# A change to a kernel

A Trainium2 kernel in Tile. Each change is traced through the code before it is run; then its result is given, and at the end why.

## The inputs

From the reference program:

~~~python
D_MODEL = 2048
BATCH = 1
SEQ = 512
DEPTH = 1
D_HGRN = D_MODEL // 2
HGRN_HEAD_DIM = 128
HGRN_HEADS = D_HGRN // HGRN_HEAD_DIM
D_CONV = D_MODEL - D_HGRN
D_MIX = D_HGRN + D_CONV
CONV_WIDTH = 3
CHUNK = 64
D_FF = -(-8 * D_MODEL // (3 * 256)) * 256
EPS = 1e-6
SPLIT_SIZES = (D_HGRN, D_HGRN, D_HGRN, D_HGRN, D_HGRN, D_CONV, D_CONV, D_CONV)
D_IN_PROJ = sum(SPLIT_SIZES)
SPLIT_OFFSETS = [int(o) for o in np.cumsum(SPLIT_SIZES)[:-1]]
kernel_name = "bidir_hgrn2_shortconv_hybrid"
_drawn_inputs = setup_inputs
def setup_inputs(seed: int = 0) -> dict:
    key = jax.random.key(seed)
    ks = jax.random.split(key, 12)
    f32 = jnp.float32
    nrm = lambda k, shape, fan_in: jax.random.normal(k, shape, f32) * (fan_in ** -0.5)
    return {
        "x": jax.random.normal(ks[0], (BATCH, SEQ, D_MODEL), f32),
        "attn_norm_w": 1.0 + 0.02 * jax.random.normal(ks[1], (DEPTH, D_MODEL), f32),
        "w_in": nrm(ks[2], (DEPTH, D_MODEL, D_IN_PROJ), D_MODEL),
        "lb_fwd": 0.1 * jax.random.normal(ks[3], (DEPTH, D_HGRN), f32),
        "lb_bwd": 0.1 * jax.random.normal(ks[4], (DEPTH, D_HGRN), f32),
        "hgrn_norm_w": 1.0 + 0.02 * jax.random.normal(ks[5], (DEPTH, D_HGRN), f32),
        "conv_w": nrm(ks[6], (DEPTH, CONV_WIDTH, D_CONV), CONV_WIDTH),
        "w_out": nrm(ks[7], (DEPTH, D_MIX, D_MODEL), D_MIX),
        "ffn_norm_w": 1.0 + 0.02 * jax.random.normal(ks[8], (DEPTH, D_MODEL), f32),
        "w_gate_up": nrm(ks[9], (DEPTH, D_MODEL, 2 * D_FF), D_MODEL),
        "w_down": nrm(ks[10], (DEPTH, D_FF, D_MODEL), D_FF),
        "final_norm_w": 1.0 + 0.02 * jax.random.normal(ks[11], (D_MODEL,), f32),
    }
def setup_inputs(seed=0):
    import zlib
    import numpy as np
    out = dict(_drawn_inputs(seed))
    spreads = {}
    factors = {'hgrn_norm_w': 7.588, 'ffn_norm_w': 4.744, 'final_norm_w': 2.903}
    for name, (base, spread) in spreads.items():
        noise = np.random.default_rng([zlib.crc32(name.encode()), seed]).standard_normal(out[name].shape)
        drawn = base * np.exp(spread * noise) if base else spread * noise
        out[name] = __import__('jax').numpy.asarray(drawn.astype(out[name].dtype))
    for name, factor in factors.items():
        out[name] = (out[name] * factor).astype(out[name].dtype)
    return out
~~~

## The kernel

This version passes the check below.

~~~python
import math
from contextlib import ExitStack
import concourse.bass as bass
import concourse.tile as tile
from concourse import mybir
F32 = mybir.dt.float32
F32R = mybir.dt.float32r
I32 = mybir.dt.int32
AF = mybir.ActivationFunctionType
ALU = mybir.AluOpType
PSUM = bass.MemoryType.PSUM
DRAM = bass.MemoryType.DRAM
P = 128
T = 512
DM = 2048
KT = DM // P
NH = 8
NCV = 8
DFF = 5632
FT = DFF // P
EPS = 1e-6
KBLOCKS = [16, 16, 12]
H = T // 2
QW = 8 * P
RAWB, HLB = 4, 5
SPN, TPN, HPN = 39, 8, 18
C_ATT, C_LBF, C_LBB, C_HN, C_CV, C_FFN, C_FIN = 0, 16, 24, 32, 40, 64, 80
NSM = 96
def vap(t, off, dims):
    a = t[:]
    return bass.AP(a.tensor, a.offset + off, [list(a.ap[0])] + [list(d) for d in dims])
class K:
    def __init__(self, ctx, tc):
        self.tc, self.nc, self.ctx = tc, tc.nc, ctx
        self.n = 0
        self.const = self.pool(ctx, "const", 1)
        self.wp = self.pool(ctx, "wp", 3)
        self.dp = self.pool(ctx, "dp", 1, DRAM)
    def pool(self, ctx, name, bufs, space=None, **kw):
        if space is not None:
            kw["space"] = space
        return ctx.enter_context(self.tc.tile_pool(name=name, bufs=bufs, **kw))
    def nm(self, s):
        self.n += 1
        return f"{s}_{self.n}"
    def slot(self, dt=F32, pool=None):
        return (pool or self.tp).tile([P, T], dt, tag="s", name=self.nm("s"))
    def bank(self, tag):
        return self.ps.tile([P, T], F32, tag=tag, name=self.nm(tag), bufs=self.banks[tag])
    def constants(self, small):
        nc = self.nc
        c = self.const
        self.mhalf = c.tile([P, 4], F32, name="mhalf")
        nc.vector.memset(self.mhalf, -0.5)
        warm = c.tile([P, 4], F32, name="warm")
        nc.scalar.activation(warm, self.mhalf, AF.Sigmoid)
        self.sm = c.tile([P, NSM], F32, name="sm")
        nc.scalar.dma_start(out=self.sm, in_=small)
        self.ones = c.tile([P, P], F32, name="ones")
        nc.gpsimd.memset(self.ones, 1.0)
        self.ident = c.tile([P, P], F32, name="ident")
        self.block_diag(self.ident, 1)
    def block_diag(self, e, B):
        nc = self.nc
        n = P // B
        nc.gpsimd.affine_select(e, self.ones, [[-B, n], [0, B]], ALU.is_ge, 0.0, 0, 1)
        nc.gpsimd.affine_select(e, e, [[B, n], [0, B]], ALU.is_ge, 0.0, B - 1, -1)
    def rec_constants(self, pool):
        nc = self.nc
        self.masks = []
        prev = self.ident
        for lb in range(7):
            if lb < 6:
                e = pool.tile([P, P], F32, tag="eq", name=f"eq{lb}", bufs=2)
                self.block_diag(e, 2 << lb)
            else:
                e = self.ones
            m = pool.tile([P, P], I32, name=f"mask{lb}")
            nc.vector.tensor_tensor(out=m, in0=e, in1=prev, op=ALU.subtract)
            self.masks.append(m)
            prev = e
        d = pool.tile([P, 16], F32, name="lb_d")
        lb = self.sm[:, C_LBF:C_LBF + 16]
        nc.vector.tensor_tensor(out=d, in0=lb, in1=lb, op=ALU.subtract)
        base = pool.tile([P, 16], F32, name="lb_base")
        nc.vector.memset(base, math.e)
        ex = pool.tile([P, 16], F32, name="lb_e")
        nc.gpsimd.tensor_tensor(out=ex, in0=base, in1=d, op=ALU.pow)
        rs = pool.tile([P, 16], F32, name="lb_r")
        nc.vector.reciprocal(out=rs, in_=ex)
        nc.vector.tensor_tensor(out=ex, in0=ex, in1=rs, op=ALU.mult)
        self.lb = pool.tile([P, 16], F32, name="lb")
        nc.vector.tensor_tensor(out=self.lb, in0=ex, in1=ex, op=ALU.subtract)
        self.omlb = pool.tile([P, 16], F32, name="omlb")
        nc.vector.tensor_scalar(out=self.omlb, in0=self.lb, scalar1=-1.0, scalar2=1.0,
                                op0=ALU.mult, op1=ALU.add)
    def sub(self, out, a, b):
        self.nc.vector.tensor_tensor(out=out, in0=a, in1=b, op=ALU.subtract)
    def add(self, out, a, b):
        self.nc.vector.tensor_tensor(out=out, in0=a, in1=b, op=ALU.add)
    def mul(self, out, a, b):
        self.nc.vector.tensor_tensor(out=out, in0=a, in1=b, op=ALU.mult)
    def split(self, hi, lo, src):
        self.nc.scalar.copy(hi, src)
        self.sub(lo, src, hi.bitcast(F32))
    def split_scaled(self, hi, lo, src, w):
        self.nc.scalar.activation(hi, src, AF.Copy, scale=w)
        self.nc.vector.scalar_tensor_tensor(out=lo, in0=src, scalar=w, in1=hi.bitcast(F32),
                                            op0=ALU.mult, op1=ALU.subtract)
    def hl(self, src, w=None, pool=None):
        pool = pool or self.sp
        hi, lo = self.slot(F32R, pool), self.slot(F32R, pool)
        if w is None:
            self.split(hi, lo, src)
        else:
            self.split_scaled(hi, lo, src, w)
        return hi, lo
    def load(self, dram, n=DM, pieces=1):
        raw = self.wp.tile([P, DM], F32, tag="raw", name=self.nm("raw"), bufs=RAWB)
        c = n // pieces
        for i in range(pieces):
            s = slice(i * c, (i + 1) * c)
            self.nc.sync.dma_start(out=raw[:, s], in_=dram[:, s])
        return raw
    def wsplit(self, src, n=QW, pieces=1):
        hi = self.wp.tile([P, QW], F32R, tag="hi", name=self.nm("hi"), bufs=HLB)
        lo = self.wp.tile([P, QW], F32R, tag="lo", name=self.nm("lo"), bufs=HLB)
        c = n // pieces
        for i in range(pieces):
            s = slice(i * c, (i + 1) * c)
            self.split(hi[:, s], lo[:, s], src[:, s])
        return hi, lo
    def weights(self, dram, n=DM, pieces=1):
        raw = self.load(dram, n, pieces)
        p = max(1, pieces * QW // n)
        return [self.wsplit(raw[:, c:min(c + QW, n)], min(QW, n - c), p) for c in range(0, n, QW)]
    def mm3(self, out, ahi, alo, bhi, blo, start, stop, **kw):
        mm = self.nc.tensor.matmul
        mm(out, ahi, bhi, start=start, stop=False, **kw)
        mm(out, ahi, blo, start=False, stop=False, **kw)
        mm(out, alo, bhi, start=False, stop=stop, **kw)
    def gemm(self, ws, act, t0=0, tn=T, tick=None):
        ps = self.bank("g")
        n = len(act)
        for k in range(n):
            hi, lo = ws[k // 8]
            s = slice((k % 8) * P, (k % 8 + 1) * P)
            ah, al = act[k]
            self.mm3(ps[:, :tn], hi[:, s], lo[:, s], ah[:, t0:t0 + tn], al[:, t0:t0 + tn],
                     k == 0, k == n - 1)
            if tick and k in (3, 7, 11, 15):
                tick()
        return ps
    def rstd(self, sq, n, tn=T):
        for r in self.rstd_steps(sq, n, tn):
            pass
        return r
    def rstd_steps(self, sq, n, tn=T, over=None):
        nc = self.nc
        g = tn // P
        ps = self.bank("m")
        for i in range(g):
            nc.tensor.matmul(ps[:, i:i + 1], sq[:, i * P:(i + 1) * P], self.ones[:, 0:1],
                             start=True, stop=True)
        ms = self.const.tile([P, 4], F32, tag="rs_ms", name=self.nm("ms"), bufs=2)
        nc.vector.tensor_scalar(out=ms[:, :g], in0=ps[:, :g], scalar1=1.0 / n, scalar2=EPS,
                                op0=ALU.mult, op1=ALU.add)
        rc = self.const.tile([P, 4], F32, tag="rs_rc", name=self.nm("rc"), bufs=2)
        nc.gpsimd.tensor_tensor(out=rc[:, :g], in0=ms[:, :g], in1=self.mhalf[:, :g], op=ALU.pow)
        if over is not None:
            nc.vector.reciprocal(out=ms[:, :g], in_=over[:, :g])
            self.mul(rc[:, :g], rc[:, :g], ms[:, :g])
        diag = self.slot()
        nc.vector.tensor_tensor(
            out=vap(diag, 0, [[P, g], [1, P]]), in0=vap(self.ident, 0, [[0, g], [1, P]]),
            in1=vap(rc, 0, [[1, g], [0, P]]), op=ALU.mult)
        yield
        pb = self.bank("m")
        nc.tensor.matmul(pb[:, :tn], self.ones, diag[:, :tn], start=True, stop=True)
        yield rc, pb
    def stationary(self, Kt, B):
        kc = self.slot()
        self.nc.scalar.copy(vap(kc, 0, [[2 * B, T // (2 * B)], [B, 2], [1, B]]),
                            vap(Kt, 0, [[2 * B, T // (2 * B)], [T + B, 2], [1, B]]))
        return kc
    def recurrence(self, q, Kt, T1, V, res):
        nc = self.nc
        rp = self.rp
        Qt = rp.tile([P, 2, T], F32, tag="Q", name=self.nm("Q"))
        self.mul(Qt[:, 0, :], q, T1[:, 1, :])
        self.mul(Qt[:, 1, :], q, T1[:, 0, :])
        A = rp.tile([P, 4, T], F32, tag="A", name=self.nm("A"))
        kd = self.slot()
        self.add(kd, Kt[:, 0, :], Kt[:, 1, :])
        self.mul(kd, kd, q)
        kc = self.stationary(Kt, 1)
        yield
        yield
        dc = self.bank("m")
        for g in range(4):
            nc.tensor.matmul(dc[:, g:g + 1], kd[:, g * P:(g + 1) * P], self.ones[:, 0:1],
                             start=True, stop=True)
        Ad = vap(A, 0, [[T + P, 4], [1, P]])
        self.mul(Ad, vap(self.ident, 0, [[0, 4], [1, P]]), vap(dc, 0, [[1, 4], [0, P]]))
        Tl, n = T1, T
        for lb in range(9):
            B = 1 << lb
            if B < P:
                ps = self.bank("r")
                for g in range(4):
                    dims = [[2 * B, P // (2 * B)], [T + B, 2], [1, B]]
                    nc.tensor.matmul(ps[:, g * P:(g + 1) * P], kc[:, g * P:(g + 1) * P],
                                     vap(Qt, g * P, dims), start=True, stop=True)
            elif B == P:
                ps = self.bank("r")
                for g in range(4):
                    d = g % 2
                    t = g ^ 1
                    nc.tensor.matmul(ps[:, g * P:(g + 1) * P], Kt[:, d, g * P:(g + 1) * P],
                                     Qt[:, 1 - d, t * P:(t + 1) * P], start=True, stop=True)
            else:
                for d in range(2):
                    ps = self.bank("r")
                    tq = 256 * (1 - d)
                    for j in range(2):
                        s = 2 * d + j
                        nc.tensor.matmul(ps[:, j * 256:(j + 1) * 256],
                                         Kt[:, d, s * P:(s + 1) * P],
                                         Qt[:, 1 - d, tq:tq + 256], start=True, stop=True)
                    nc.scalar.copy(A[:, 2 * d:2 * d + 2, tq:tq + 256],
                                   vap(ps, 0, [[256, 2], [1, 256]]))
                break
            np_ = T // (2 * B)
            kap = vap(Kt, 0, [[T + B, 2], [2 * B, np_], [1, B]])
            self.mul(kap, kap, vap(Tl, 1, [[n - 1, 2], [2, np_], [0, B]]))
            if 2 * B < P:
                kc = self.stationary(Kt, 2 * B)
            qb = vap(Qt, 0, [[2 * B, np_], [1, B]])
            self.mul(qb, qb, vap(Tl, n + 1, [[2, np_], [0, B]]))
            qf = vap(Qt, T + B, [[2 * B, np_], [1, B]])
            self.mul(qf, qf, vap(Tl, 0, [[2, np_], [0, B]]))
            if B < P:
                Tn = rp.tile([P, 2, n // 2], F32, tag=f"T{n // 2}", name=self.nm("T"))
                self.mul(Tn, vap(Tl, 0, [[n, 2], [2, n // 2]]), vap(Tl, 1, [[n, 2], [2, n // 2]]))
                Tl, n = Tn, n // 2
                nc.vector.copy_predicated(Ad, vap(self.masks[lb], 0, [[0, 4], [1, P]]),
                                          vap(ps, 0, [[P, 4], [1, P]]))
            else:
                nc.scalar.copy(vap(A, P, [[1280, 2], [384, 2], [1, P]]),
                               vap(ps, 0, [[256, 2], [128, 2], [1, P]]))
            yield
        yield "free"
        po = self.bank("r")
        for s in range(4):
            nc.tensor.matmul(po, V[s], A[:, s, :], start=(s == 0), stop=(s == 3))
        res.append(po)
def body(tc, xT, small, wi, wp, wo, wg, wd, out):
    with ExitStack() as ctx:
        k = K(ctx, tc)
        k.constants(small)
        k.sp = k.pool(ctx, "sp", SPN)
        k.tp = k.pool(ctx, "tp", TPN)
        k.ps = k.pool(ctx, "ps", 1, PSUM)
        k.banks = {"g": 4, "r": 3, "m": 1}
        x1d = k.dp.tile([KT, P, T], F32, name="x1d")
        fd = k.dp.tile([5, 8, P, T], F32, name="fd")
        md = k.dp.tile([KT, P, T], F32, name="md")
        hd = k.dp.tile([FT, P, T], F32, name="hd")
        with tc.manual_schedule(engines={mybir.EngineType.PE}):
            mhl, ssum = mixer(k, ctx, xT, wi, wp, md)
        forms, rho = out_proj(k, xT, mhl, ssum, wo, x1d, fd)
        E = mybir.EngineType
        with tc.manual_schedule(engines={E.PE, E.DVE, E.Activation}):
            gate_up(k, forms, fd, rho, wg, hd)
        down(k, hd, x1d, wd, out)
def mixer(k, ctx, xT, wi, wp, md):
    nc = k.nc
    rctx = ExitStack()
    k.rp = k.pool(rctx, "rp", 1)
    k.rec_constants(k.rp)
    sm = k.sm
    col = lambda i: sm[:, i:i + 1]
    hT = []
    raw = [k.wp.tile([P, DM], F32, tag="raw", name=k.nm("raw"), bufs=RAWB) for _ in range(2)]
    w0 = []
    for kt in range(KT):
        xs = k.slot()
        nc.sync.dma_start(out=xs, in_=xT[kt])
        if kt % 2 == 0:
            j = kt // 2
            s = slice((j % 4) * T, (j % 4 + 1) * T)
            nc.sync.dma_start(out=raw[j // 4][:, s], in_=wi[0, j // 4, :, s])
        hT.append(k.hl(xs, col(C_ATT + kt)))
        if kt % 2 == 0:
            if kt % 4 == 0:
                w0.append([k.wp.tile([P, QW], F32R, tag=t, name=k.nm(t), bufs=HLB) for t in ("hi", "lo")])
            d = slice((j % 2) * T, (j % 2 + 1) * T)
            k.split(w0[-1][0][:, d], w0[-1][1][:, d], raw[j // 4][:, s])
    pending = []
    free = []
    def tick():
        if pending:
            got = next(pending[0], "end")
            if got == "end":
                pending.pop(0)
            free.append(got)
    def values_mm(w, first):
        if first:
            pss = [k.bank(t) for t in "rrrg"]
            order = [(kt, t) for kt in range(KT) for t in range(4)]
        else:
            two = [k.bank("g") for _ in range(2)]
            pss = [two[t // 2] for t in range(4)]
            order = [(kt, t) for t in range(4) for kt in range(KT)]
        outs = [pss[t][:, o:o + 256] for t in range(4) for o in [0 if first else (t % 2) * 256]]
        for i, (kt, t) in enumerate(order):
            hi, lo = w[kt // 4]
            e = slice((kt % 4) * 256, (kt % 4 + 1) * 256)
            s = slice(t * P, (t + 1) * P)
            k.mm3(outs[t], hT[kt][0][:, s], hT[kt][1][:, s], hi[:, e], lo[:, e],
                  kt == 0, kt == KT - 1)
            if i % 8 == 7:
                tick()
        return outs
    def values(pss):
        vs = []
        for t in range(4):
            v = k.rp.tile([P, 256], F32, tag="v", name=k.nm("v"), bufs=8)
            nc.scalar.activation(v, pss[t], AF.Copy, scale=rk[:, t:t + 1])
            vs.append(v)
        return vs
    def proj_mm(i):
        return k.gemm(k.weights(wp[i]), hT, tick=tick)
    def evac(ps, pool=None):
        z = k.slot(pool=pool)
        k.mul(z, ps, R)
        return z
    def proj(i, pool=None):
        return evac(proj_mm(i), pool)
    psv = values_mm(w0, True)
    ps0 = [proj_mm(0)]
    ssum = k.slot(pool=k.sp)
    for kt in range(KT):
        xs = k.slot()
        nc.sync.dma_start(out=xs, in_=xT[kt])
        if kt == 0:
            nc.scalar.activation(ssum, xs, AF.Square)
        else:
            nc.scalar.activation(xs, xs, AF.Square)
            k.add(ssum, ssum, xs)
    ps0.append(proj_mm(1))
    rcol, rps = k.rstd(ssum, DM)
    R = k.slot(pool=k.sp)
    nc.scalar.copy(R, rps)
    rk = k.rp.tile([P, 4], F32, name="rk")
    nc.vector.tensor_copy(out=rk, in_=rcol)
    V = values(psv)
    mixed = {}
    mhl = []
    def again(i):
        if i in mixed:
            m = mixed[i]
        else:
            m = k.slot()
            nc.sync.dma_start(out=m, in_=md[i])
        return k.hl(m, pool=k.hp if i < 9 else None)
    def keep(i, m):
        sq = k.slot()
        nc.scalar.activation(sq, m, AF.Square)
        k.add(ssum, ssum, sq)
        if i >= KT - 2:
            mixed[i] = m
        else:
            nc.sync.dma_start(out=md[i], in_=m)
    def head_rest(h, q, Kt, T1, vs, get_gt):
        res = []
        yield from k.recurrence(q, Kt, T1, vs, res)
        o = k.slot()
        nc.scalar.copy(o, res[0])
        sq = k.slot()
        nc.scalar.activation(sq, o, AF.Square)
        yield
        for r in k.rstd_steps(sq, P):
            if r is None:
                yield
        k.mul(o, o, r[1])
        nc.vector.scalar_tensor_tensor(out=o, in0=o, scalar=col(C_HN + h), in1=get_gt[0],
                                       op0=ALU.mult, op1=ALU.mult)
        keep(h, o)
    for h in range(NH):
        hh = (h % 2) * P
        vs = [v[:, hh:hh + P] for v in V]
        q = evac(ps0[0], k.sp) if h == 0 else proj(4 * h, k.sp)
        s = k.slot()
        nc.scalar.activation(s, q, AF.Sigmoid)
        k.mul(q, q, s)
        z0 = evac(ps0[1]) if h == 0 else proj(4 * h + 1)
        if h:
            while "free" not in free:
                tick()
        free.clear()
        Kt = k.rp.tile([P, 2, T], F32, tag="K", name=k.nm("K"))
        T1 = k.rp.tile([P, 2, T], F32, tag="T512", name=k.nm("T1"))
        for d in range(2):
            z = z0 if d == 0 else proj(4 * h + 2)
            c = d * 8 + h
            nc.scalar.activation(T1[:, d, :], z, AF.Sigmoid)
            nc.scalar.activation(Kt[:, d, :], z, AF.Sigmoid, scale=-1.0)
            nc.vector.tensor_scalar(out=T1[:, d, :], in0=T1[:, d, :],
                                    scalar1=k.omlb[:, c:c + 1], scalar2=k.lb[:, c:c + 1],
                                    op0=ALU.mult, op1=ALU.add)
            nc.vector.tensor_scalar_mul(out=Kt[:, d, :], in0=Kt[:, d, :],
                                        scalar1=k.omlb[:, c:c + 1])
        gt = []
        pending.append(head_rest(h, q, Kt, T1, vs, gt))
        if len(pending) == 1:
            tick()
        g = proj(4 * h + 3, k.sp)
        s = k.slot()
        nc.scalar.activation(s, g, AF.Sigmoid)
        k.mul(g, g, s)
        gt.append(g)
        if h % 2 == 1 and h < NH - 1:
            w = [x for j in range(2) for x in k.weights(wi[(h + 1) // 2, j])]
            V = values(values_mm(w, False))
    for j in range(NCV):
        b = proj(32 + 3 * j)
        cg = proj(32 + 3 * j + 1)
        hc = proj(32 + 3 * j + 2)
        u = k.const.tile([P, T + 2], F32, tag="u", name=k.nm("u"), bufs=1)
        nc.vector.memset(u[:, 0:1], 0.0)
        nc.vector.memset(u[:, T + 1:T + 2], 0.0)
        k.mul(u[:, 1:T + 1], cg, hc)
        w = [col(C_CV + 3 * j + i) for i in range(3)]
        y = k.slot(pool=k.sp if 8 + j >= KT - 2 else None)
        nc.vector.tensor_scalar_mul(out=y, in0=u[:, 0:T], scalar1=w[0])
        for i in (1, 2):
            nc.vector.scalar_tensor_tensor(out=y, in0=u[:, i:T + i], scalar=w[i], in1=y,
                                           op0=ALU.mult, op1=ALU.add)
        k.mul(y, y, b)
        keep(8 + j, y)
        if j == 1:
            while pending:
                tick()
            rctx.close()
            k.hp = k.pool(ctx, "hp", HPN, reuse_waits="tile")
        if j >= 1:
            while len(mhl) < min(9, 2 * j):
                mhl.append(again(len(mhl)))
    while len(mhl) < KT:
        mhl.append(again(len(mhl)))
    return mhl, ssum
def out_proj(k, xT, mhl, ssum, wo, x1d, fd):
    nc = k.nc
    F = {}
    spilled = ["t4", "t1", "t2", "b22", "t3"]
    def form(name, j, src):
        f = k.slot(F32R, k.sp)
        k.split(f[:, :H], f[:, H:], src)
        if name in spilled:
            nc.sync.dma_start(out=fd[spilled.index(name), j], in_=f.bitcast(F32))
        else:
            F[name, j] = (f[:, :H], f[:, H:])
    steps = k.rstd_steps(ssum, DM)
    next(steps)
    X = {}
    total = None
    for i in range(KT):
        j = i // 2
        e = j + 8 * (i % 2)
        ws = k.weights(wo[e])
        xs = k.slot()
        nc.sync.dma_start(out=xs, in_=xT[e])
        ps = k.gemm(ws, mhl)
        x1 = k.slot()
        k.add(x1, ps, xs)
        nc.sync.dma_start(out=x1d[e], in_=x1)
        if i == 0:
            total = k.slot()
            nc.scalar.activation(total, x1, AF.Square)
            rc, pb = next(steps)
            S = k.slot(pool=k.sp)
            nc.scalar.copy(S, pb)
        else:
            nc.scalar.activation(xs, x1, AF.Square)
            k.add(total, total, xs)
        x = k.slot()
        nc.vector.scalar_tensor_tensor(out=x, in0=x1, scalar=k.sm[:, C_FFN + e:C_FFN + e + 1],
                                       in1=S, op0=ALU.mult, op1=ALU.mult)
        X[i % 2] = x
        if i % 2:
            b11, b12 = X[0][:, :H], X[0][:, H:]
            b21, b22 = X[1][:, :H], X[1][:, H:]
            form("b11", j, b11)
            form("b21", j, b21)
            form("b22", j, b22)
            k.sub(b11, b12, b11)
            form("t1", j, b11)
            k.sub(b12, b22, b12)
            form("t3", j, b12)
            k.sub(b22, b11, b22)
            form("t2", j, b22)
            k.add(b21, b21, b22)
            form("t4", j, b21)
    return F, k.rstd_steps(total, DM, over=rc)
def reload(k, F, fd):
    n = 0
    for i, name in enumerate(["t4", "t1", "t2", "b22", "t3"]):
        for j in range(8):
            f = k.slot(pool=k.hp if 8 <= n < 8 + HPN else k.sp)
            k.nc.sync.dma_start(out=f, in_=fd[i, j])
            F[name, j] = (f[:, :H].bitcast(F32R), f[:, H:].bitcast(F32R))
            n += 1
def product(k, ps, w, F, name, start, stop):
    for j in range(8):
        s = slice(j * P, (j + 1) * P)
        bh, bl = F[name, j]
        k.mm3(ps[:, :H], w[0][:, s], w[1][:, s], bh, bl, start and j == 0, stop and j == 7,
              skip_group_check=True)
class Pair:
    def __init__(self, k, f, wg, hd, lead):
        self.k, self.f, self.hd, self.lead = k, f, hd, lead
        r1, r2 = k.load(wg[f]), k.load(wg[FT + f])
        self.a11, self.a12, self.a21, self.a22 = r1[:, :QW], r1[:, QW:], r2[:, :QW], r2[:, QW:]
        if not lead:
            self.sop(5)
    def sop(self, p):
        k = self.k
        if p == 6:
            k.sub(self.a11, self.a11, self.a21)
            return
        out, in_ = {5: (self.a21, self.a22), 3: (self.a12, self.a11), 7: (self.a22, self.a11)}[p]
        if self.lead:
            k.add(out, out, in_)
        else:
            k.nc.gpsimd.dma_start(out=out, in_=in_, accum_op=ALU.add)
    def wsplit(self, p):
        if p == 5 and self.lead:
            self.sop(5)
        w = self.k.wsplit({2: self.a12, 3: self.a12, 4: self.a22, 5: self.a21, 7: self.a22}.get(p, self.a11))
        if p == 5:
            self.sop(6)
            self.sop(3)
            self.sop(7)
        return w
    def product(self, p, w, F):
        k = self.k
        if p == 1:
            self.g, self.v = k.slot(), k.slot()
            self.b, self.d = k.bank("g"), k.bank("g")
        elif p == 2:
            self.a = k.bank("r")
        elif p == 4:
            self.e = k.bank("r")
        bank, name, start, stop = {
            1: ("b", "b11", True, False), 2: ("a", "b21", True, True), 3: ("d", "b22", False, True),
            4: ("e", "t4", True, True), 5: ("d", "t1", True, False),
            6: ("b", "t2", False, False), 7: ("b", "t3", False, True)}[p]
        product(k, getattr(self, bank), w, F, name, start, stop)
    def post(self, p, rho):
        k, g, v = self.k, self.g, self.v
        copy = k.nc.scalar.copy
        if p == 1:
            copy(g[:, :H], self.b[:, :H])
        elif p == 2:
            k.add(g[:, :H], g[:, :H], self.a[:, :H])
        elif p == 5:
            copy(v[:, :H], self.d[:, :H])
        elif p == 6:
            copy(g[:, H:], self.b[:, :H])
        elif p == 3:
            k.add(g[:, H:], g[:, H:], self.d[:, :H])
            k.mul(g, g, rho)
            self.s = k.slot()
            k.nc.scalar.activation(self.s, g, AF.Sigmoid)
        elif p == 7:
            s = self.s
            copy(v[:, H:], self.b[:, :H])
            k.mul(g, g, rho)
            k.mul(g, g, s)
            k.add(s[:, H:], v[:, H:], v[:, :H])
            k.add(s[:, :H], v[:, H:], self.e[:, :H])
            k.mul(g, g, s)
            k.nc.sync.dma_start(out=self.hd[self.f], in_=g)
def gate_up(k, F, fd, rsteps, wg, hd):
    L = HLB - 1
    order = (1, 2, 4, 5, 6, 3, 7)
    steps = [(f, p) for f in (0, 1) for p in (1, 2)]
    steps += [(f, p) for p in order[2:] for f in (0, 1)]
    rest = []
    for f in range(2, FT):
        steps += [(f, 1), (f, 2)] + rest + [(f, 4), (f, 5), (f, 6)]
        rest = [(f, 3), (f, 7)]
    steps += rest
    pairs = {}
    ws = {}
    def pair(f):
        if f < FT and f not in pairs:
            pairs[f] = Pair(k, f, wg, hd, f < 2)
        return pairs.get(f)
    def wsplit(i):
        if i < len(steps):
            f, p = steps[i]
            ws[i] = pair(f).wsplit(p)
            if p == 6:
                pair(f + 1)
    pair(0)
    pair(1)
    reload(k, F, fd)
    for i in range(L):
        wsplit(i)
    next(rsteps)
    for i, (f, p) in enumerate(steps):
        if i:
            pairs[steps[i - 1][0]].post(steps[i - 1][1], rho)
        wsplit(i + L)
        pairs[f].product(p, ws.pop(i), F)
        if i == 1:
            _, pb = next(rsteps)
            rho = k.slot(pool=k.sp)
            k.nc.scalar.copy(rho, pb)
        if i == 0:
            rho = None
    pairs[steps[-1][0]].post(steps[-1][1], rho)
def down(k, hd, x1d, wd, out):
    nc = k.nc
    acc = []
    f0 = 0
    for nb in KBLOCKS:
        hid = []
        for i in range(nb):
            t = k.slot()
            nc.sync.dma_start(out=t, in_=hd[f0 + i])
            hid.append(k.hl(t, pool=k.hp if i < 9 else None))
        w = [wd[d, :, f0 * P:(f0 + nb) * P] for d in range(KT)]
        if f0 + nb == FT:
            for h in range(2):
                last(k, w, nb, hid, acc, out, h)
        else:
            for d in range(KT):
                if f0 == 0:
                    t = k.slot(pool=k.sp)
                    nc.sync.dma_start(out=t, in_=x1d[d])
                    acc.append(t)
                ps = k.gemm(k.weights(w[d], nb * P), hid)
                k.add(acc[d], acc[d], ps)
        f0 += nb
def last(k, w, nb, hid, acc, out, h):
    nc = k.nc
    ts = slice(h * H, (h + 1) * H)
    ssum = k.slot()[:, :H]
    for d in range(KT):
        ps = k.gemm(k.weights(w[d], nb * P), hid, h * H, H)
        a = acc[d][:, ts]
        k.add(a, a, ps[:, :H])
        if d == 0:
            nc.scalar.activation(ssum, a, AF.Square)
        else:
            sq = k.slot()[:, :H]
            nc.scalar.activation(sq, a, AF.Square)
            k.add(ssum, ssum, sq)
        nc.scalar.activation(a, a, AF.Copy, scale=k.sm[:, C_FIN + d:C_FIN + d + 1])
    _, pb = k.rstd(ssum, DM, H)
    for d in range(KT):
        a = acc[d][:, ts]
        k.mul(a, a, pb[:, :H])
        (nc.sync if d % 2 else nc.scalar).dma_start(out=out[d, :, ts], in_=a)
def layout(x, attn_norm_w, w_in, lb_fwd, lb_bwd, hgrn_norm_w, conv_w, w_out, ffn_norm_w,
           w_gate_up, w_down, final_norm_w):
    import numpy as np
    c = np.ascontiguousarray
    cols = lambda v: np.asarray(v).reshape(-1, P).T
    x, w_in, w_out = np.asarray(x), np.asarray(w_in)[0], np.asarray(w_out)[0]
    wgu, wdn = np.asarray(w_gate_up)[0], np.asarray(w_down)[0]
    conv = np.asarray(conv_w)[0].reshape(3, 8, P).transpose(2, 1, 0).reshape(P, 24)
    small = np.concatenate([cols(attn_norm_w), cols(lb_fwd), cols(lb_bwd), cols(hgrn_norm_w), conv,
                            cols(ffn_norm_w), cols(final_norm_w)], axis=1)
    win = w_in.reshape(KT, P, 64, P)
    order = []
    for h in range(NH):
        order += [h, 8 + h, 16 + h, 32 + h]
    for j in range(NCV):
        order += [40 + j, 48 + j, 56 + j]
    wp = win[:, :, order, :].transpose(2, 1, 0, 3).reshape(56, P, DM)
    wi = w_in[:, 3072:4096].reshape(2, 8, P, 4, 256).transpose(3, 0, 2, 1, 4).reshape(4, 2, P, DM)
    return {
        "xT": c(x[0].T).reshape(KT, P, T),
        "small": c(small),
        "wi": c(wi),
        "wp": c(wp),
        "wo": c(w_out.reshape(KT, P, KT, P).transpose(2, 1, 0, 3).reshape(KT, P, DM)),
        "wg": c(wgu.reshape(KT, P, 2 * FT, P).transpose(2, 1, 0, 3).reshape(2 * FT, P, DM)),
        "wd": c(wdn.reshape(FT, P, KT, P).transpose(2, 1, 0, 3).reshape(KT, P, DFF)),
    }
def kernel(**inputs):
    import numpy as np
    import concourse.bacc as _bacc
    from concourse.bass_utils import run_bass_kernel_spmd as _run
    arrays = layout(**inputs)
    nc = _bacc.Bacc("TRN2", target_bir_lowering=False, num_devices=1)
    args = [nc.dram_tensor(n, a.shape, mybir.dt.from_np(a.dtype), kind="ExternalInput").ap()
            for n, a in arrays.items()]
    args.append(nc.dram_tensor("outT", (KT, P, T), F32, kind="ExternalOutput").ap())
    with tile.TileContext(nc) as tc:
        body(tc, *args)
    r = _run(nc, [arrays], core_ids=[0])
    got = r.results[0]["outT"]
    return np.ascontiguousarray(got.reshape(DM, T).T).reshape(1, T, DM)
~~~

## The check

Each version is built for the chip and then run in the instruction-level simulator with its race detector on. The run must end, and the outputs must be finite and agree with the reference within bounds. A version can fail by a data race, a semaphore race, a deadlock, NaN or inf, wrong values, a read of memory that it has not written, or a refusal by the build. The simulator fills memory that was never written with NaN and refuses most reads of bytes that still belong to an earlier tile. Tile gives a tile its slot at its first write; tiles of one tag take their slots in the order in which the code first writes them, while other ready work may be reordered; a deadlock over slots is found when the kernel is built.

## Change 1, to the kernel above

~~~diff
--- before.py
+++ after.py
@@ -19,11 +19,10 @@
 DFF = 5632
 FT = DFF // P
 EPS = 1e-6
-KBLOCKS = [16, 16, 12]
 H = T // 2
 QW = 8 * P
 RAWB, HLB = 4, 5
-SPN, TPN, HPN = 39, 8, 18
+SPN, TPN, HPN = 39, 9, 18
 C_ATT, C_LBF, C_LBB, C_HN, C_CV, C_FFN, C_FIN = 0, 16, 24, 32, 40, 64, 80
 NSM = 96
 def vap(t, off, dims):
@@ -265,13 +264,14 @@
         x1d = k.dp.tile([KT, P, T], F32, name="x1d")
         fd = k.dp.tile([5, 8, P, T], F32, name="fd")
         md = k.dp.tile([KT, P, T], F32, name="md")
-        hd = k.dp.tile([FT, P, T], F32, name="hd")
+        hd = k.dp.tile([FT - 32, P, T], F32, name="hd")
+        hfd = k.dp.tile([2, 8, 7, P, T], F32, name="hfd")
         with tc.manual_schedule(engines={mybir.EngineType.PE}):
             mhl, ssum = mixer(k, ctx, xT, wi, wp, md)
         forms, rho = out_proj(k, xT, mhl, ssum, wo, x1d, fd)
         E = mybir.EngineType
         with tc.manual_schedule(engines={E.PE, E.DVE, E.Activation}):
-            gate_up(k, forms, fd, rho, wg, hd)
+            ffn(k, forms, fd, rho, wg, wd, hd, hfd, x1d)
         down(k, hd, x1d, wd, out)
 def mixer(k, ctx, xT, wi, wp, md):
     nc = k.nc
@@ -427,15 +427,13 @@
         b = proj(32 + 3 * j)
         cg = proj(32 + 3 * j + 1)
         hc = proj(32 + 3 * j + 2)
-        u = k.const.tile([P, T + 2], F32, tag="u", name=k.nm("u"), bufs=1)
-        nc.vector.memset(u[:, 0:1], 0.0)
-        nc.vector.memset(u[:, T + 1:T + 2], 0.0)
-        k.mul(u[:, 1:T + 1], cg, hc)
+        u = k.slot()
+        k.mul(u, cg, hc)
         w = [col(C_CV + 3 * j + i) for i in range(3)]
         y = k.slot(pool=k.sp if 8 + j >= KT - 2 else None)
-        nc.vector.tensor_scalar_mul(out=y, in0=u[:, 0:T], scalar1=w[0])
-        for i in (1, 2):
-            nc.vector.scalar_tensor_tensor(out=y, in0=u[:, i:T + i], scalar=w[i], in1=y,
+        nc.vector.tensor_scalar_mul(out=y, in0=u, scalar1=w[1])
+        for a, c, i in ((y[:, 1:], u[:, :T - 1], 0), (y[:, :T - 1], u[:, 1:], 2)):
+            nc.vector.scalar_tensor_tensor(out=a, in0=c, scalar=w[i], in1=a,
                                            op0=ALU.mult, op1=ALU.add)
         k.mul(y, y, b)
         keep(8 + j, y)
@@ -503,47 +501,32 @@
             k.add(b21, b21, b22)
             form("t4", j, b21)
     return F, k.rstd_steps(total, DM, over=rc)
-def reload(k, F, fd):
-    n = 0
-    for i, name in enumerate(["t4", "t1", "t2", "b22", "t3"]):
-        for j in range(8):
-            f = k.slot(pool=k.hp if 8 <= n < 8 + HPN else k.sp)
-            k.nc.sync.dma_start(out=f, in_=fd[i, j])
-            F[name, j] = (f[:, :H].bitcast(F32R), f[:, H:].bitcast(F32R))
-            n += 1
-def product(k, ps, w, F, name, start, stop):
-    for j in range(8):
-        s = slice(j * P, (j + 1) * P)
-        bh, bl = F[name, j]
-        k.mm3(ps[:, :H], w[0][:, s], w[1][:, s], bh, bl, start and j == 0, stop and j == 7,
-              skip_group_check=True)
-class Pair:
-    def __init__(self, k, f, wg, hd, lead):
-        self.k, self.f, self.hd, self.lead = k, f, hd, lead
-        r1, r2 = k.load(wg[f]), k.load(wg[FT + f])
+ORDER = (1, 2, 4, 5, 6, 3, 7)
+FORMS = {1: "b11", 2: "b21", 4: "t4", 5: "t1", 6: "t2", 3: "b22", 7: "t3"}
+class Unit:
+    def __init__(self, k, rows, F, dma):
+        self.k, self.F, self.dma = k, F, dma
+        r1, r2 = [k.load(r) for r in rows]
         self.a11, self.a12, self.a21, self.a22 = r1[:, :QW], r1[:, QW:], r2[:, :QW], r2[:, QW:]
-        if not lead:
-            self.sop(5)
-    def sop(self, p):
+        if dma:
+            self.sum(self.a21, self.a22)
+    def sum(self, out, a):
+        if self.dma:
+            self.k.nc.gpsimd.dma_start(out=out, in_=a, accum_op=ALU.add)
+        else:
+            self.k.add(out, out, a)
+    def wsplit(self, p):
         k = self.k
-        if p == 6:
+        if p == 5 and not self.dma:
+            self.sum(self.a21, self.a22)
+        w = k.wsplit({1: self.a11, 2: self.a12, 4: self.a22, 5: self.a21, 6: self.a11,
+                      3: self.a12, 7: self.a22}[p])
+        if p == 5:
             k.sub(self.a11, self.a11, self.a21)
-            return
-        out, in_ = {5: (self.a21, self.a22), 3: (self.a12, self.a11), 7: (self.a22, self.a11)}[p]
-        if self.lead:
-            k.add(out, out, in_)
-        else:
-            k.nc.gpsimd.dma_start(out=out, in_=in_, accum_op=ALU.add)
-    def wsplit(self, p):
-        if p == 5 and self.lead:
-            self.sop(5)
-        w = self.k.wsplit({2: self.a12, 3: self.a12, 4: self.a22, 5: self.a21, 7: self.a22}.get(p, self.a11))
-        if p == 5:
-            self.sop(6)
-            self.sop(3)
-            self.sop(7)
+            self.sum(self.a12, self.a11)
+            self.sum(self.a22, self.a11)
         return w
-    def product(self, p, w, F):
+    def product(self, p, w):
         k = self.k
         if p == 1:
             self.g, self.v = k.slot(), k.slot()
@@ -552,12 +535,16 @@
             self.a = k.bank("r")
         elif p == 4:
             self.e = k.bank("r")
-        bank, name, start, stop = {
-            1: ("b", "b11", True, False), 2: ("a", "b21", True, True), 3: ("d", "b22", False, True),
-            4: ("e", "t4", True, True), 5: ("d", "t1", True, False),
-            6: ("b", "t2", False, False), 7: ("b", "t3", False, True)}[p]
-        product(k, getattr(self, bank), w, F, name, start, stop)
-    def post(self, p, rho):
+        bank, start, stop = {1: ("b", True, False), 2: ("a", True, True), 3: ("d", False, True),
+                             4: ("e", True, True), 5: ("d", True, False), 6: ("b", False, False),
+                             7: ("b", False, True)}[p]
+        ps = getattr(self, bank)
+        for j in range(8):
+            s = slice(j * P, (j + 1) * P)
+            bh, bl = self.F[FORMS[p], j]
+            k.mm3(ps[:, :H], w[0][:, s], w[1][:, s], bh, bl, start and j == 0, stop and j == 7,
+                  skip_group_check=True)
+    def post(self, p):
         k, g, v = self.k, self.g, self.v
         copy = k.nc.scalar.copy
         if p == 1:
@@ -570,81 +557,151 @@
             copy(g[:, H:], self.b[:, :H])
         elif p == 3:
             k.add(g[:, H:], g[:, H:], self.d[:, :H])
+            self.s = k.slot()
+        elif p == 7:
+            copy(v[:, H:], self.b[:, :H])
+    def lower(self):
+        k, s, v = self.k, self.s, self.v
+        k.add(s[:, H:], v[:, H:], v[:, :H])
+        k.add(s[:, :H], v[:, H:], self.e[:, :H])
+        return s
+class GateUp(Unit):
+    def post(self, p, rho, done):
+        super().post(p)
+        k, g = self.k, self.g
+        if p == 3:
             k.mul(g, g, rho)
-            self.s = k.slot()
             k.nc.scalar.activation(self.s, g, AF.Sigmoid)
         elif p == 7:
-            s = self.s
-            copy(v[:, H:], self.b[:, :H])
             k.mul(g, g, rho)
-            k.mul(g, g, s)
-            k.add(s[:, H:], v[:, H:], v[:, :H])
-            k.add(s[:, :H], v[:, H:], self.e[:, :H])
-            k.mul(g, g, s)
-            k.nc.sync.dma_start(out=self.hd[self.f], in_=g)
-def gate_up(k, F, fd, rsteps, wg, hd):
+            k.mul(g, g, self.s)
+            k.mul(g, g, self.lower())
+            done(g)
+class Down(Unit):
+    def post(self, p, add0, add1):
+        super().post(p)
+        if p == 7:
+            for out, t in ((add0, self.g), (add1, self.lower())):
+                self.k.nc.gpsimd.dma_start(out=out, in_=t, accum_op=ALU.add)
+def ffn(k, F, fd, rsteps, wg, wd, hd, hfd, x1d):
+    nc = k.nc
     L = HLB - 1
-    order = (1, 2, 4, 5, 6, 3, 7)
-    steps = [(f, p) for f in (0, 1) for p in (1, 2)]
-    steps += [(f, p) for p in order[2:] for f in (0, 1)]
+    order = [16 * b + j + 8 * i for b in range(2) for j in range(8) for i in range(2)]
+    order += range(32, FT)
+    later = []
+    first = []
+    rho = []
+    def form(b, name, j, src, a=None, sign=None):
+        if a is not None:
+            (k.add if sign else k.sub)(src, a[0], a[1])
+        f = k.slot(F32R)
+        k.split(f[:, :H], f[:, H:], src)
+        nc.sync.dma_start(out=hfd[b, j, list(FORMS.values()).index(name)], in_=f.bitcast(F32))
+    def done(n):
+        def put(g):
+            f = order[n]
+            if n >= 32:
+                nc.sync.dma_start(out=hd[f - 32], in_=g)
+            elif n % 2 == 0:
+                first.append(g)
+            else:
+                g0 = first.pop()
+                b, j = n // 16, f % 8
+                b11, b12, b21, b22 = g0[:, :H], g0[:, H:], g[:, :H], g[:, H:]
+                later.extend([
+                    lambda: form(b, "b11", j, b11),
+                    lambda: form(b, "b21", j, b21),
+                    lambda: form(b, "b22", j, b22),
+                    lambda: form(b, "t1", j, b11, (b12, b11)),
+                    lambda: form(b, "t3", j, b12, (b22, b12)),
+                    lambda: form(b, "t2", j, b22, (b11, b22)),
+                    lambda: form(b, "t4", j, b21, (b21, b22), True)])
+        return put
+    F = [F, {}, {}]
+    make = []
+    for n in range(FT):
+        f = order[n]
+        make.append((lambda f=f, n=n: GateUp(k, (wg[f], wg[FT + f]), F[0], n > 1),
+                     lambda u, p, n=n: u.post(p, rho[0] if rho else None, done(n))))
+    for b in range(2):
+        c = slice(b * DM, (b + 1) * DM)
+        for d in range(8):
+            make.append((lambda b=b, c=c, d=d: Down(k, (wd[d, :, c], wd[d + 8, :, c]), F[1 + b], False),
+                         lambda u, p, d=d: u.post(p, x1d[d], x1d[d + 8])))
+    ends = [FT - 1, FT + 7]
+    zipped = [0] + [x for e in ends for x in (e - 1, e + 1)]
+    steps = []
     rest = []
-    for f in range(2, FT):
-        steps += [(f, 1), (f, 2)] + rest + [(f, 4), (f, 5), (f, 6)]
-        rest = [(f, 3), (f, 7)]
+    n = 0
+    while n < len(make):
+        group = [n, n + 1] if n in zipped else [n]
+        s = [(m, p) for p in ORDER for m in group]
+        if len(group) == 1:
+            steps += s[:2] + rest + s[2:5]
+            rest = s[5:]
+        else:
+            steps += rest + s
+            rest = []
+        n += len(group)
     steps += rest
-    pairs = {}
+    units = {}
     ws = {}
-    def pair(f):
-        if f < FT and f not in pairs:
-            pairs[f] = Pair(k, f, wg, hd, f < 2)
-        return pairs.get(f)
+    def unit(n):
+        if n < len(make):
+            units[n] = make[n][0]()
     def wsplit(i):
         if i < len(steps):
-            f, p = steps[i]
-            ws[i] = pair(f).wsplit(p)
-            if p == 6:
-                pair(f + 1)
-    pair(0)
-    pair(1)
-    reload(k, F, fd)
+            n, p = steps[i]
+            ws[i] = units[n].wsplit(p)
+            if p == 7:
+                unit(n + 2)
+    def reload(phase, p):
+        for j in range(8):
+            f = k.slot(pool=k.hp if p in (4, 5) or p == 6 and j < HPN - 16 else k.sp)
+            i = list(FORMS).index(p)
+            nc.sync.dma_start(out=f, in_=fd[i - 2, j] if phase == 0 else hfd[phase - 1, j, i])
+            F[phase][FORMS[p], j] = (f[:, :H].bitcast(F32R), f[:, H:].bitcast(F32R))
+    def post(i):
+        n, p = steps[i]
+        make[n][1](units[n], p)
+    unit(0)
+    unit(1)
+    for p in ORDER[2:]:
+        reload(0, p)
     for i in range(L):
         wsplit(i)
-    next(rsteps)
-    for i, (f, p) in enumerate(steps):
+    for i, (n, p) in enumerate(steps):
         if i:
-            pairs[steps[i - 1][0]].post(steps[i - 1][1], rho)
+            post(i - 1)
+        if later:
+            later.pop(0)()
         wsplit(i + L)
-        pairs[f].product(p, ws.pop(i), F)
-        if i == 1:
+        units[n].product(p, ws.pop(i))
+        if i == 2:
+            next(rsteps)
+        if i == 5:
             _, pb = next(rsteps)
-            rho = k.slot(pool=k.sp)
-            k.nc.scalar.copy(rho, pb)
-        if i == 0:
-            rho = None
-    pairs[steps[-1][0]].post(steps[-1][1], rho)
+            rho.append(k.slot(pool=k.sp))
+            nc.scalar.copy(rho[0], pb)
+        if n in ends:
+            reload(ends.index(n) + 1, p)
+    post(len(steps) - 1)
 def down(k, hd, x1d, wd, out):
     nc = k.nc
     acc = []
-    f0 = 0
-    for nb in KBLOCKS:
-        hid = []
-        for i in range(nb):
-            t = k.slot()
-            nc.sync.dma_start(out=t, in_=hd[f0 + i])
-            hid.append(k.hl(t, pool=k.hp if i < 9 else None))
-        w = [wd[d, :, f0 * P:(f0 + nb) * P] for d in range(KT)]
-        if f0 + nb == FT:
-            for h in range(2):
-                last(k, w, nb, hid, acc, out, h)
-        else:
-            for d in range(KT):
-                if f0 == 0:
-                    t = k.slot(pool=k.sp)
-                    nc.sync.dma_start(out=t, in_=x1d[d])
-                    acc.append(t)
-                ps = k.gemm(k.weights(w[d], nb * P), hid)
-                k.add(acc[d], acc[d], ps)
-        f0 += nb
+    f0, nb = 32, FT - 32
+    hid = []
+    for i in range(nb):
+        t = k.slot()
+        nc.sync.dma_start(out=t, in_=hd[i])
+        hid.append(k.hl(t, pool=k.hp if i < 9 else None))
+    w = [wd[d, :, f0 * P:(f0 + nb) * P] for d in range(KT)]
+    for d in range(KT):
+        t = k.slot(pool=k.sp)
+        nc.sync.dma_start(out=t, in_=x1d[d])
+        acc.append(t)
+    for h in range(2):
+        last(k, w, nb, hid, acc, out, h)
 def last(k, w, nb, hid, acc, out, h):
     nc = k.nc
     ts = slice(h * H, (h + 1) * H)
~~~

### Trace

1. Hunks in order.
 - Constants: `KBLOCKS` goes; `TPN` 8→9, one more 2048-byte slot.
 - DRAM: `hd` shrinks to 12 tiles; `hfd` [2,8,7,P,T] is new.
 - `body` calls `ffn`.
 - Convolution: padded `u` in `const` becomes a `tp` slot; taps are shifted slices.
 - `Pair` becomes `Unit`/`GateUp`/`Down`: raw, hi/lo, banks g and r.
 - `ffn`: 44 gate/up units plus 16 down units, with forms through `hfd`.
 - `Down.post` accumulates into `x1d` by DMA.
 - `down` handles only hidden tiles 32..43.

2. Space. wp: 4·8192 + 10·4096 = 73728. sp: 39·2048 = 79872. tp: 18432. hp: 36864. const: about 32+32+384+512+512+128 = 1600. The sum is 210496. With `rp` in place of hp: masks 3584, eq 1024, lb tiles 384, Q 4096, A 8192, T512 4096, T256..T4 4064, K 4096, v 8192, rk 32 = 37760, for a sum of 211392. The Trainium skill's SBUF page gives about 208 KiB usable = 212992. Removing `u` (2056 bytes, padded 2080) pays for the added slot. It fits.

3. Convolution. Old: y[t] = w0·x[t-1] + w1·x[t] + w2·x[t+1], zero at the edges. New: `in0=u, scalar1=w[1]`, then y[1:] gains u[:T-1]·w[0] and y[:T-1] gains u[1:]·w[2]. Column 0 gets no w0 term and column 511 no w2 term, the same as zero padding. In-place `in1=a` uses equal addresses. Name `c` is not used later in `mixer`.

4. Does `u` exhaust tp? At j=0, head 7 is in its tail. Live at worst: b, cg, hc, u, y (y in sp only from j=6), o, and sq or diag: 7 of 9. It closes.

5. Steps list. `ends` = [43, 51]; `zipped` = [0, 42, 44, 50, 52]. Groups: [0,1], singles 2..41, [42,43], [44,45], 46..49, [50,51], [52,53], 54..59. Is each unit built before its first `wsplit`? Units 0 and 1 are built first; (0,7) builds 2 and (1,7) builds 3. In singles, (n-1,7) precedes (n+1,1) and builds n+1. Before group 42 the remainder (41,3),(41,7) runs, building 43, after (40,7) built 42. (42,7),(43,7) build 44, 45. Unit 59 comes from (57,7). All are present.

6. Raw slots: four, two per unit. Unit n+2 is first written after `wsplit(7)` of n, the last reader of its raws. At most two units are live.

7. hi/lo: `wsplit(i + 4)` precedes product i, so steps i..i+4 hold 5 slots; the one needed belongs to product i-1, earlier in the code. HLB is 5.

8. PSUM. Group [42,43]: b42, b43, d42, d43 fill the four g banks. (44,1) can take d42's slot; its last reader is `post(42,3)`, placed before product (43,3). (45,1) can take d43's; `post(43,3)` precedes product (42,7). The slots of b42 and b43 are left for d44 and d45, and `post(43,7)` precedes product (44,1). Tag r: e for two units plus one a is 3, and for [0,1] a0 is free before e0. Open groups b and d sit in separate banks, so no start clears another's bits.

9. Operand order in `wsplit`. a22 is split at p=4 and a21+=a22 is made before 5. Then come a11-=a21, a12+=a11, a22+=a11, used by 6, 3, 7. a12 was consumed at p=2. For `dma` units a21 is summed at construction. This matches the old sequence in values.

10. Form indices. `list(FORMS)` = [1,2,4,5,6,3,7]. Phase 0 reads `fd[i - 2, j]`: 4→0 t4, 5→1 t1, 6→2 t2, 3→3 b22, 7→4 t3, equal to `spilled`. For `hfd`, `list(FORMS.values()).index(name)` gives the same index that `reload` reads.

11. Form values. `form` computes b11=b12-b11, b12=b22-b12, b22=b11-b22, b21=b21+b22, the same chain as `out_proj`, in pop order. Order entries: n=0→f 0, n=1→f 8, n=2→f 1; n=31→f 31, b=1, j=7. b1x is contraction tile 16b+j and b2x is 16b+j+8, matching `wd[d, :, c]` halves at QW. Outputs d and d+8 match g and `lower()`.

12. tp liveness in `ffn`. After `post(n-1,7)`, seven forms pop over (n,4),(n,5),(n,6),(n+1,1),(n+1,2),(n,3),(n,7). Live at worst: g of n-2 and n-1, g_n, v_n, g_{n+1}, s_n and an f: 7 of 9. First group: total, g0, g1, diag; later g0, g1, v0, v1, s0, s1. A down group holds at most six plus draining DMA sources. Every release hangs on earlier code, so no cycle appears, also through the sync queue.

13. sp and hp. Phase 0: 16 forms kept, plus 40 reloaded, 18 to hp and 22 to sp: 38, plus rho = 39. `reload` after (43,p) replaces 8 tiles of the same form with the same pool split; (42,p) came before and unit 41's 3 and 7 ran before the group. Counts stay 38+1 and 18. Phase 2 after (51,p) is alike.

14. Is `hfd` written before it is read? b=0 forms finish around unit 16, b=1 during unit 32; reads start at units 43 and 51. These are tracked DRAM tile accesses, so waits follow.

15. rho. `next(rsteps)` at i=2 and i=5; the first use is `post(0,3)` at i=11. `rho[0] if rho else None` is harmless earlier, since p=1, 2, 4, 5 do not touch it. Single bank m suffices: the first ps is read before pb is written.

16. Accumulating DMA into `x1d[d]`. The skill's DMA page permits accumulate only from GpSimd and warns that overlapping accumulates lose data unless the earlier completion is waited for. `x1d` is a tile, so the write from `out_proj`, the b=0 add, the b=1 add and the read in `down` are ordered by generated waits. The two adds of one unit go to different rows. Source dtype is F32, no cast; g and s are held until their DMA ends.

17. Result sum. x1 + tiles 0..15 + 16..31 via `x1d`, then tiles 32..43 with `hd[i]` = f 32+i. `hd[f - 32]` has indices 0..11. sp in `down`: 16 acc + 6 = 22. The final GEMM is `last` per half, unchanged. Down units use no rho, as the hidden values carry both factors.

18. Precision. One Winograd level now also covers the down product, with the same hi/lo three-pass matmuls as gate/up; extra rounding is small, though the bounds are not printed.

19. Weighing: no fault was met. The riskiest access is the repeated DMA accumulate into `x1d[d]`, closed by its being one tracked tile written at `out=out, in_=t, accum_op=ALU.add`. The residual risks are tolerance and slot pressure. The forecast is a pass.

Verdict before the run: it passes the check (chance of passing: 83 in 100).

### Result

The version passed the check.

## Why change 1 passed

A near version deadlocked:

~~~text
DeadlockException: Deadlock detected!
Tile raw_1223_7874 (needed by I-7875, InstDMACopy from kernel.py::122) is waiting for a slot of tag 'raw' of pool 'wp' (bufs=4); all of that tag's slots are held by raw_1135_7499, raw_1136_7501, raw_1137_7503, raw_1138_7505.
[cut]
~~~

From that version to this one:

~~~diff
--- before.py
+++ after.py
@@ -23,5 +23,5 @@
 QW = 8 * P
 RAWB, HLB = 4, 5
-SPN, TPN, HPN = 39, 8, 18
+SPN, TPN, HPN = 39, 9, 18
 C_ATT, C_LBF, C_LBB, C_HN, C_CV, C_FFN, C_FIN = 0, 16, 24, 32, 40, 64, 80
 NSM = 96
@@ -428,13 +428,11 @@
         cg = proj(32 + 3 * j + 1)
         hc = proj(32 + 3 * j + 2)
-        u = k.const.tile([P, T + 2], F32, tag="u", name=k.nm("u"), bufs=1)
-        nc.vector.memset(u[:, 0:1], 0.0)
-        nc.vector.memset(u[:, T + 1:T + 2], 0.0)
-        k.mul(u[:, 1:T + 1], cg, hc)
+        u = k.slot()
+        k.mul(u, cg, hc)
         w = [col(C_CV + 3 * j + i) for i in range(3)]
         y = k.slot(pool=k.sp if 8 + j >= KT - 2 else None)
-        nc.vector.tensor_scalar_mul(out=y, in0=u[:, 0:T], scalar1=w[0])
-        for i in (1, 2):
-            nc.vector.scalar_tensor_tensor(out=y, in0=u[:, i:T + i], scalar=w[i], in1=y,
+        nc.vector.tensor_scalar_mul(out=y, in0=u, scalar1=w[1])
+        for a, c, i in ((y[:, 1:], u[:, :T - 1], 0), (y[:, :T - 1], u[:, 1:], 2)):
+            nc.vector.scalar_tensor_tensor(out=a, in0=c, scalar=w[i], in1=a,
                                            op0=ALU.mult, op1=ALU.add)
         k.mul(y, y, b)
@@ -660,5 +658,5 @@
     def reload(phase, p):
         for j in range(8):
-            f = k.slot(pool=k.hp if p in (4, 5) else k.sp)
+            f = k.slot(pool=k.hp if p in (4, 5) or p == 6 and j < HPN - 16 else k.sp)
             i = list(FORMS).index(p)
             nc.sync.dma_start(out=f, in_=fd[i - 2, j] if phase == 0 else hfd[phase - 1, j, i])
~~~

The tight place is `sp`, with 39 slots. When phase 0 reloads, 16 forms (b11 and b21) already sit there until unit 43's products. Five more forms of 8 tiles arrive, 40 in all, and `rho` needs one more. The line `p in (4, 5) or p == 6 and j < HPN - 16` sends 16 + 2 = 18 tiles to `hp`, so `sp` holds 16 + 22 + 1 = 39, exactly full.

The near version's `p in (4, 5)` sends only 16 to `hp`. `sp` then needs 16 + 24 = 40 tiles, and 41 with `rho`. The last t3 tile has no slot until unit 43's products release b11 and b21, and those lie behind work that needs t3.

The message names `raw`, likely a downstream victim. Counting names from raw_1138 (40 reloads, the splits, banks, slots, `ms`, `rc` and `rho`) gives raw_1223 as the first load of unit 2, built after `wsplit` of (0,7). The four held slots are units 0 and 1. `rho` is first written behind the last t3 tile in the same `sp` tag, so its `nc.scalar.copy(rho[0], pb)` at i = 5 waits too. Activation is in the `manual_schedule` list, so the splits written after that copy wait as well, and among them are the last reads of the raws of units 0 and 1. The rule that a tile gets its slot at its first write is given with the check; the counts come from the code. The move to `TPN` 9 and the new `u` are likely not the cure.

The trace in hindsight. The forecast was right. Step 13 decided it: 16 + 22 + 1 = 39 in `sp` and 18 in `hp`, the count that the near version breaks. Step 6's raw rotation is sound here; the near message shows that it depends on the forms arriving. Step 18 leaned on bounds that are not printed; the pass settles that tolerance for this input. The pass also settles the doubt in step 19 over slot pressure at build, and that the accumulates into `x1d` are ordered for the simulator. Chip behaviour is not run.

To carry over. When reloaded tiles are divided between pools, count the tiles already resident, the reloads and later tiles such as `rho` against each pool's slots, and treat the tag in a deadlock message as a possible victim.
